# A change to a kernel

A Trainium2 kernel in raw Bass. Each change is traced through the code before it is run; then its result is given, and at the end why.

## The inputs

From the reference program:

~~~python
D_MODEL = 1024
BATCH = 1
SEQ = 512
DEPTH = 1
CHUNK = 64
N_META = 16
Q_BLOCK = 128
EPS = 1e-6
ROPE_THETA = 10000.0
CONV_W = 256
CONV_K = 3
MLA_HEADS = 8
QK_NOPE = 64
QK_ROPE = 32
QK_HEAD = QK_NOPE + QK_ROPE
V_HEAD = 64
MLA_W = MLA_HEADS * V_HEAD
Q_RANK = 256
KV_RANK = 128
RET_HEADS = 4
RET_HEAD = 64
RET_W = RET_HEADS * RET_HEAD
D_MIX = CONV_W + MLA_W + RET_W
IN_SPLITS = (CONV_W, CONV_W, CONV_W, CONV_W, Q_RANK, KV_RANK, QK_ROPE, MLA_W, RET_W, RET_W, RET_W, RET_W)
D_IN = int(np.sum(IN_SPLITS))
IN_OFFSETS = tuple(int(o) for o in np.cumsum(IN_SPLITS)[:-1])
MEM_LEN = 256
GLA_HEADS = 4
GLA_DK = D_MODEL // 8
GLA_DV = D_MODEL // 4
GLA_GATE_RANK = 16
GLA_GATE_TEMP = 16.0
GLA_CHUNK = 64
DSA_HEADS = 8
DSA_KV_HEADS = 2
DSA_HEAD_DIM = 128
IDX_HEADS = 8
IDX_DIM = 64
IDX_TOPK_MAX = 256
MEM_HEADS = 4
MEM_HEAD_DIM = D_MODEL // 4
N_GROUPS = 4
EXPERTS_PER_GROUP = 4
N_EXPERTS = N_GROUPS * EXPERTS_PER_GROUP
EXPERT_TOPK = 2
D_EXPERT = D_MODEL // 4
def setup_inputs(seed=0):
    out = dict(first_inputs(seed))
    for name, value in second_inputs(seed + 1).items():
        if name != "x":
            out[name + "_2"] = value
    return out
def setup_inputs(seed=0):
    import zlib
    import numpy as np
    out = dict(_drawn_inputs(seed))
    spreads = {}
    factors = {'conv_b': 3.946,
     'q_a_norm': 5.877,
     'kv_a_norm': 3.555,
     'q_norm': 8.0,
     'k_norm': 4.273,
     'g_mem_2': 6.32,
     'gla_norm_2': 31.957,
     'dsa_q_norm_2': 28.918,
     'dsa_k_norm_2': 26.239,
     'idx_k_norm_2': 14.692,
     'mem_q_norm_2': 8.0,
     'mem_k_norm_2': 7.805,
     'b_r1_2': 61.921,
     'b_r2_2': 56.877,
     'b_gla_a2_2': 3.387,
     'g_ffn_2': 8.0}
    for name, (base, spread) in spreads.items():
        noise = np.random.default_rng([zlib.crc32(name.encode()), seed]).standard_normal(out[name].shape)
        drawn = base * np.exp(spread * noise) if base else spread * noise
        out[name] = jnp.asarray(drawn.astype(out[name].dtype))
    for name, factor in factors.items():
        out[name] = (out[name] * factor).astype(out[name].dtype)
    return out
~~~

## The kernel

This version passes the check below. Parts that the changes do not touch are left out, as marked.

~~~python
from contextlib import ExitStack
import numpy as np
import concourse.bass as bass
from concourse import mybir
F32 = mybir.dt.float32
F32R = mybir.dt.float32r
ALU = mybir.AluOpType
ACTF = mybir.ActivationFunctionType
X = mybir.AxisListType.X
P = 128
D = 1024
KC = D // P
SEQ = 512
NT = SEQ // P
N_META = 16
L = SEQ + N_META
EPS = 1e-6
CHUNK = 64
QKN, QKR, VH = 64, 32, 64
QKH = QKN + QKR
MLA_H = 8
RET_H, RET_D = 4, 64
MEM = 256
GLA_H, GLA_DV = 4, 256
# ... lines 25 to 28 left out
N_EXP = 16
# ... lines 30 to 55 left out
    def done(self, *keys):
        self.count[self.section] += 1
        for key in keys:
            assert key not in self.at, key
            self.at[key] = (self.section, self.count[self.section])
        return self.sems[self.section], 1
    def after(self, *key):
        section, value = self.known.get(key, (self.section, 1)) if not self.ends else self.known[key]
        return self.sems[section], value
    def end_of(self, section):
        return self.sems[section], self.ends.get(section, 1)
def weight_items(w):
    items = {}
    def add(name, src, cols, chunks=KC, per=2):
        n = sum(b - a for a, b in cols)
        units = []
        for k0 in range(0, chunks, per):
            pieces, at = [], 0
            for a, b in cols:
                pieces.append((at, at + b - a, src[P * k0:P * (k0 + per), a:b].rearrange("(k p) n -> p k n", p=P)))
                at += b - a
            units.append((list(range(k0, k0 + per)), n, pieces))
        items[name] = units
# ... lines 79 to 114 left out
    branch(2, w["w_o_mem_2"])
    for n in range(2):
# ... lines 117 to 122 stand in the diff
SMALL = ("k_rope", "small2")
BY_FEATURE = ("conv_a", "conv_b", "latent", "mla_z", "gla_q", "gla_k", "idx_q")
META_ROW = ("w_ukv0", "w_ukv1")
META_COLS = {"ret_qk": slice(256, 512), "ret_vz": slice(0, 256)}
# ... lines 127 to 152 left out
    order = [("mla_transposes", 0), ("mla_transposes", 1)]
# ... lines 154 to 175 left out
    last = item("w_out1")
# ... lines 177 to 179 left out
    for i, step in enumerate(these):
# ... lines 181 to 185 left out
def make_order():
    order = [("constants",), ("norm", "h")]
# ... lines 188 to 222 left out
    last = [[("part", "w_out21", u, b) for u in range(KC // 2)] for b in range(NT)]
    order += last[0]
    order += [last[1][0], ("r_turn", 0), last[1][1], ("r_stat", 0), ("r_logits", 0)] + last[1][2:]
    order += [last[2][0], ("r_turn", 1), last[2][1], ("r_stat", 1), ("r_logits", 1), ("route", 0)] + last[2][2:] + [("rank", 0)]
    order += [last[3][0], ("r_turn", 2), ("pos", 0), last[3][1], ("r_stat", 2), ("r_logits", 2), ("route", 1)] + last[3][2:]
    order += [("r_turn", 3), ("rank", 1), ("pos", 1), ("r_stat", 3), ("r_logits", 3), ("route", 2), ("rank", 2), ("pos", 2)]
# ... lines 229 to 235 stand in the diff
NORMS = {"h": "ln_w", "h2": "g_mix_2", "mem": "g_mem_2"}
def program(nc, w, out, known):
    order = make_order()
    items = weight_items(w)
    units, first_unit = [], {}
    for step in order:
# ... lines 242 to 244 left out
    x_rows = nc.dram_tensor("x_rows", (N_EXP * E_ROWS, D), F32, kind="Internal").ap()
    mem_keys = nc.dram_tensor("mem_keys", (P, 8 * MEM), F32, kind="Internal").ap()
    mem_vals = nc.dram_tensor("mem_vals", (P, 2 * D), F32, kind="Internal").ap()
    y_rows = nc.dram_tensor("y_rows", (N_EXP * E_ROWS, D), F32, kind="Internal").ap()
    with ExitStack() as ctx:
        base = 16512
        def sb(name, shape, at_kb, dt=F32):
            assert base + at_kb * 1024 + 4 * int(np.prod(shape[1:])) <= nc.sbuf_usable_end, name
            return nc.alloc_sbuf_tensor_at(name, shape, dt, offset=base + round(at_kb * 32) * 32)
        def semaphore(name):
            return ctx.enter_context(nc.semaphore(name))
        ps = ctx.enter_context(nc.psum_tensor("ps", [P, 8, 512], F32))
# ... lines 257 to 264 left out
        x1 = sb("x1", [P, NT, D], 113)
        gains = sb("gains", [P, 64], 129)
        ident = sb("ident", [P, P], 129.25)
# ... lines 268 to 272 left out
        sm = sb("sm", [P, 4, 32], 134)
        SC = 134.5
# ... lines 275 to 378 left out
        xs_over = sb("xs_over", [P, NT, D], 48)
        zeros_over = sb("zeros_over", [P, D], 64)
        xrT = sb("xrT", [P, 2, KC, P], SC + 57.5)
        RS = SC + 65.5
# ... lines 383 to 389 left out
        base16 = sb("base16", [P, 16], RS + 3.0625)
        rank = sb("rank", [P, 4], RS + 3.125)
        r_hot = sb("r_hot", [P, NT, 16], RS + 3.25)
        r_one = sb("r_one", [P, NT, 16], RS + 3.5)
        r_at = sb("r_at", [P, NT, 16], RS + 3.75)
        rt = sb("rt", [P, 16, 16], RS + 4)
        r_e4 = sb("r_e4", [P, NT, 16], RS + 5)
        pos = sb("pos", [P, NT, 2], RS + 5.25, mybir.dt.uint32)
        over = sb("over", [P, 1], RS + 5.3125, mybir.dt.int32)
        count = sb("count", [P, 1], RS + 5.34375)
        share = sb("share", [P, 2, 4], RS + 5.375)
        rs_sq = sb("rs_sq", [P, 4, 4], RS + 5.40625)
        xe = sb("xe", [P, X_BUFS, D], 81)
        xeT = sb("xeT", [P, 2, KC, P], 93)
        ye = sb("ye", [P, 2, D], 101)
# ... lines 405 to 411 stand in the diff
        gla_in = semaphore("gla_in")
        mem_landed = semaphore("mem_landed")
        mem_spilled, mem_back = semaphore("mem_spilled"), semaphore("mem_back")
        route_in = semaphore("route_in")
        gu_in = [semaphore(f"gu_in{i}") for i in range(E_SETS)]
        dn_in = [semaphore(f"dn_in{i}") for i in range(E_SETS)]
        xe_in = [semaphore(f"xe_in{i}") for i in range(X_BUFS)]
        ye_out = [semaphore(f"ye_out{i}") for i in range(2)]
        scattered = semaphore("scattered")
        filled, straight = semaphore("filled"), semaphore("straight")
        over_start, over_filled = semaphore("over_start"), semaphore("over_filled")
# ... lines 423 to 428 stand in the diff
            total[g % RAW_SLOTS] += 16 * len(pieces)
            landed.append(total[g % RAW_SLOTS])
        const_in = semaphore("const_in")
        mask_in = semaphore("mask_in")
        gains_in = [semaphore(f"gains_in{i}") for i in range(2)]
        zeroed = semaphore("zeroed")
        x_in = semaphore("x_in")
        rope_in = semaphore("rope_in")
        decay_in = semaphore("decay_in")
        stored = semaphore("stored")
        LAST = "combined"
        sections = sections_of(order)
        PE = Progress(nc, ctx, "tensor", sections, known)
        ACT = Progress(nc, ctx, "scalar", sections, known)
        DVE = Progress(nc, ctx, "vector", sections, known)
# ... lines 444 to 490 left out
        def expert_rows(rows, e, b=0):
            return rows.rearrange("(r e) d -> e r d", e=N_EXP)[e, P * b:P * b + P, :]
# ... lines 493 to 502 left out
        def load_up(eng, e, s, landed):
            for i, name in enumerate(("w_gate_2", "w_up_2")):
                eng.dma_start(gu[s][:, i, :, :], w[name][0, e].rearrange("(p k) n -> p k n", k=KC)).then_inc(landed, 16)
        def load_down(eng, e, s, landed):
            eng.dma_start(dn[s][:, :, :], w["w_down_2"][0, e].rearrange("(p c) n -> p c n", c=2)).then_inc(landed, 16)
# ... lines 508 to 586 left out
        def _(sp):
# ... lines 588 to 615 left out
            fill_at = range(first_unit["ret_vz"], first_unit["w_out1"] + 4)
            names = {first_unit[name] + u: (name, u) for name in first_unit for u in range(n_units(name))}
            for g, (chunks, n, pieces) in enumerate(units):
# ... lines 619 to 621 left out
                for a, b, src in pieces:
                    sp.dma_start(slot[:, :, a:b], src).then_inc(w_landed[g % RAW_SLOTS], 16)
# ... lines 624 to 631 stand in the diff
                    if names[g] == ("gla_v0", 0):
                        sp.wait_ge(*ACT.after("mkT", KC - 1))
# ... lines 634 to 646 left out
            for e in range(X_BUFS):
                sp.dma_start(xe[:, e, :], expert_rows(x_rows, e)).then_inc(xe_in[e], 16)
# ... lines 649 to 651 left out
            for e in range(N_EXP + 1):
                if e + E_SETS < N_EXP:
                    sp.wait_ge(*PE.after("up", e))
                    load_up(sp, e + E_SETS, e % E_SETS, gu_in[e % E_SETS])
                if e + X_BUFS < N_EXP:
                    sp.wait_ge(*PE.after("xT", e, 1))
                    sp.dma_start(xe[:, e % X_BUFS, :], expert_rows(x_rows, e + X_BUFS)).then_inc(xe_in[e % X_BUFS], 16)
                if e == 0:
                    continue
# ... lines 661 to 672 stand in the diff
            pool.memset(g_rows[:, :], 0.0).then_inc(zeroed, 1)
# ... lines 674 to 678 left out
            def split_low(upto):
                for g in range(fill[0], upto):
# ... lines 681 to 683 left out
                    hi, lo = split_slot(g)
                    pool.tensor_tensor(lo[:, 0:a], raw[:, g % RAW_SLOTS, 0:a], hi[:, 0:a].bitcast(F32),
                                       ALU.subtract).then_inc(*POOL.done(("w_lo", g)))
                fill[0] = max(fill[0], upto)
            def mla_norm_keys(t):
# ... lines 689 to 692 left out
                pool.tensor_tensor(x3, x3, ss[0:rows, 4, at:at + 8].unsqueeze(2).to_broadcast([rows, MLA_H, QKH]),
                                   ALU.mult).then_inc(*POOL.done(("hn1", "k", t)))
                pool.wait_ge(*POOL.after("hn1", "k", t))
                pool.tensor_tensor(x3, x3, qk_gain[0:rows, 1, :].unsqueeze(1).to_broadcast([rows, MLA_H, QKH]),
# ... lines 697 to 703 stand in the diff
                    for i in range(2):
# ... lines 705 to 714 stand in the diff
                        pool.dma_start(expert_rows(x_rows, e, b), zeros_over[:, :]).then_inc(over_filled, 16)
                    pool.wait_ge(over_filled, 16 * len(OVER))
                    for t in range(NT):
                        for i in range(2):
# ... lines 719 to 742 stand in the diff
                elif step == "barrier":
                    barrier(pool, a[0])
                    POOL.section = a[0]
                elif step == "route_start":
                    pool.wait_ge(*PE.after("m_O", NT * MEM_H - 1))
                    pool.memset(all_ones[:, :], float(N_EXP)).then_inc(*POOL.done(("all_ones",)))
# ... lines 749 to 752 left out
                elif step == "pos":
# ... lines 754 to 759 stand in the diff
            readers = {b: [] for b in range(8)}
            def claim(bank, *who):
                for engine, key in readers[bank]:
                    pe.wait_ge(*engine.after(*key))
                readers[bank] = list(who)
# ... lines 765 to 1109 left out
            def mem_values(j):
                h, t = divmod(j, NT)
                pe.wait_ge(*ACT.after("m_PT", j))
                for c in range(2):
# ... lines 1114 to 1116 left out
                    for b in range(2):
                        mm = pe.matmul(ps[:, bank, P * t:P * t + P], mv[:, b, 2 * P * h + P * c:2 * P * h + P * (c + 1)],
                                       m_probT[:, j % 2, P * b:P * b + P], start=(b == 0), stop=(b == 1))
                mm.then_inc(*PE.done(("m_O", j)))
            def r_turn(t):
# ... lines 1122 to 1124 left out
                for k in range(KC):
                    tr = pe.transpose(ps[:, 4 + k // 4, P * (k % 4):P * (k % 4) + P], x1[:, t, P * k:P * k + P], ident[:, :])
                tr.then_inc(*PE.done(("xrT", t)))
            def r_logits(t):
# ... lines 1129 to 1132 left out
                for k in range(KC):
                    mm = pe.matmul(ps[:, 6, 20 * t:20 * t + 20], xrT[:, t % 2, k, :], w_rg[:, k, :], start=(k == 0),
                                   stop=(k == KC - 1), skip_group_check=True)
# ... lines 1136 to 1142 stand in the diff
                    pe.wait_ge(*DVE.after("pos0", i - 1))
                pe.wait_ge(*DVE.after("r_hot", i))
                for t in BLOCKS[i]:
                    for b in range(t + 1):
                        mm = pe.matmul(ps[:, 7, 16 * t:16 * t + 16], (before_t if b == t else all_ones)[:, :], r_hot[:, b, :],
                                       start=(b == 0), stop=(b == t), skip_group_check=True)
                mm.then_inc(*PE.done(("ranked", i)))
                if i == len(BLOCKS) - 1:
                    claim(6, (DVE, ("over",)))
                    for t in range(NT):
                        mm = pe.matmul(ps[:, 6, 80:96], all_ones[:, :], r_hot[:, t, :], start=(t == 0), stop=(t == NT - 1),
                                       skip_group_check=True)
                    mm.then_inc(*PE.done(("counts",)))
            def x_turn(e):
# ... lines 1157 to 1159 left out
                for k in range(KC):
                    tr = pe.transpose(ps[:, k // 4, P * (k % 4):P * (k % 4) + P], xe[:, e % X_BUFS, P * k:P * k + P], ident[:, :])
                    if k % 4 == 3:
                        tr.then_inc(*PE.done(("xT", e, k // 4)))
            def up_product(bank, s, i):
                for k in range(KC):
                    mm = pe.matmul(ps[:, bank, :], xeT[:, i, k, :], gu[s][:, :, k, :], start=(k == 0), stop=(k == KC - 1))
                return mm
            def down_product(s, i):
                for n in range(2):
                    for c in range(2):
                        mm = pe.matmul(ps[:, 5 + n, :], hidT[:, i, P * c:P * c + P], dn[s][:, c, 512 * n:512 * n + 512],
                                       start=(c == 0), stop=(c == 1))
                return mm
            def turned(i):
                for c in range(2):
                    tr = pe.transpose(ps[:, 4, P * c:P * c + P], hid[:, i, P * c:P * c + P], ident[:, :])
                return tr
            def up(e):
# ... lines 1179 to 1182 left out
                up_product(2 + e % 2, e % E_SETS, e % 2).then_inc(*PE.done(("up", e)))
            def turn(e):
                claim(4, (ACT, ("hidT", e)))
                pe.wait_ge(*DVE.after("hid", e))
# ... lines 1187 to 1199 stand in the diff
                            tr = pe.transpose(ps[:, k // 4, P * (k % 4):P * (k % 4) + P], xe[:, 0, P * k:P * k + P], ident[:, :])
# ... lines 1201 to 1211 stand in the diff
                pe.wait_ge(zeroed, 2)
# ... lines 1213 to 1222 left out
            def mix_ret():
                for c in range(4, 6):
                    bank = 6 + c % 2
                    claim(bank, (DVE, ("mix_lo", 2 + c)))
                    for t in range(NT):
                        pe.wait_ge(*DVE.after("y_ret", t))
                        tr = pe.transpose(ps[:, bank, P * t:P * t + P], y_ret[:, t, P * (c - 4):P * (c - 3)], ident[:, :])
                    tr.then_inc(*PE.done(("mixT", 2 + c)))
            pe.wait_ge(const_in, 48)
            for step, *a in order:
# ... lines 1233 to 1301 left out
                elif step == "x_turn":
                    x_turn(*a)
                elif step == "up":
                    up(*a)
                elif step == "turn":
                    turn(*a)
                elif step == "down":
# ... lines 1309 to 1314 stand in the diff
        @block.scalar
        def _(act):
# ... lines 1317 to 1501 left out
            def r_stat(t):
# ... lines 1503 to 1508 left out
                nc.scalar.activation(xs_ffn[:, t, :].rearrange("r (k p) -> r k p", k=KC), x1[:, t, :].rearrange("r (p k) -> r k p", k=KC),
                                     ACTF.Copy, scale=rs_sq[:, 2, t:t + 1]).then_inc(*ACT.done(("xs_ffn", t)))
            def r_weights():
                act.wait_ge(*DVE.after("r_g"))
                nc.scalar.activation(rt[:, 2, :], rt[:, 2, :], ACTF.Exp).then_inc(*ACT.done(("r_eg",)))
                act.wait_ge(*DVE.after("r_d"))
                nc.scalar.activation(rt[:, 9, 0:4], rt[:, 9, 0:4], ACTF.Exp).then_inc(*ACT.done(("r_ed",)))
            def up(e):
                act.wait_ge(*PE.after("up", e))
# ... lines 1518 to 1521 left out
            def turn(e):
                act.wait_ge(*PE.after("turn", e))
# ... lines 1524 to 1538 stand in the diff
                                             scale=rs_sq[:, 2, t:t + 1]).then_inc(over_start, 1)
                    for i in range(len(OVER)):
                        act.wait_ge(over_pe, 4 * i + 2)
                        nc.scalar.activation(e_silu[:, 0, :], ps[:, 2, 0:D_EXP], ACTF.Silu).then_inc(over_act, 1)
                        act.wait_ge(over_pe, 4 * i + 3)
                        nc.scalar.activation(hidT[:, 0, :], ps[:, 4, 0:D_EXP], ACTF.Copy).then_inc(over_act, 1)
                with act.Else():
                    nc.scalar.activation(e_silu[0:1, 0, 0:1], ones[0:1, 0:1], ACTF.Copy).then_inc(straight, 1)
# ... lines 1547 to 1683 left out
            def route_start():
                act.wait_ge(*PE.after("m_O", NT * MEM_H - 1))
                act.dma_start(r_bias[:, 0:4], w["b_r1_2"][0].partition_broadcast(P)).then_inc(route_in, 16)
                act.dma_start(r_bias[:, 4:20], w["b_r2_2"][0].partition_broadcast(P)).then_inc(route_in, 16)
                act.dma_start(w_r[:, :, 0:4], w["w_r1_2"][0].rearrange("(k p) n -> p k n", p=P)).then_inc(route_in, 16)
# ... lines 1689 to 1694 stand in the diff
                act.wait_ge(*PE.after("T", "h", "meta"))
# ... lines 1696 to 1750 left out
            def mix_ret():
                for c in range(4, 6):
                    act.wait_ge(*PE.after("mixT", 2 + c))
                    nc.scalar.activation(mix_hi[:, 2 + c, :], ps[:, 6 + c % 2, :], ACTF.Copy,
                                         scale=col("ret_norm")).then_inc(*ACT.done(("mix_hi", 2 + c)))
            steps = {"mla_sums": mla_sums, "mla_scores": mla_scores, "mla_turn": mla_turn, "ret_start": ret_start,
                     "ret_values": ret_values, "ret_norm": ret_norm, "mix_mla": mix_mla, "mix_ret": mix_ret, "gla_low": gla_low, "gla_decays": gla_decays,
                     "gla_turn": gla_turn, "gla_values": gla_values, "mix": mix, "idx_key": idx_key,
# ... lines 1759 to 1765 stand in the diff
            for step, *a in order:
                if step == "part" and a[0].startswith("gate") and a[1] == a[2] == 0:
# ... lines 1768 to 1772 left out
                    c = D * b + 512 * n
                    act.dma_start(gate_bias[:, n, :], w["b_gate_2"][0, c:c + 512].partition_broadcast(P)).then_inc(bias_in[n], 16)
# ... lines 1775 to 1806 left out
        def _(dve):
# ... lines 1808 to 2135 left out
            def linked(tag):
                step_at = [0]
                def link(ins, *names):
                    step_at[0] += 1
                    ins.then_inc(*DVE.done((tag, step_at[0]), *names))
                    dve.wait_ge(*DVE.after(tag, step_at[0]))
                return link
            def r_start():
# ... lines 2144 to 2150 stand in the diff
            def r_stat(t):
                dve.wait_ge(*ACT.after("r_ss", t))
                mean(("r", t), rs_sq[:, 1, t:t + 1], rs_sq[:, 0, t:t + 1], D)
# ... lines 2154 to 2158 left out
            def route(i):
                ts = BLOCKS[i]
                n, a, b = len(ts), ts[0], ts[-1] + 1
                link = linked(("route", i))
# ... lines 2163 to 2188 left out
            def place(i):
                ts = BLOCKS[i]
                n, a, b = len(ts), ts[0], ts[-1] + 1
                link = linked(("pos", i))
# ... lines 2193 to 2195 left out
                link(dve.tensor_tensor(r_one[:, a:b, :], r_one[:, a:b, :], r_at[:, a:b, :], ALU.mult))
                link(dve.tensor_tensor(r_at[:, a:b, :], r_hot[:, a:b, :], r_at[:, a:b, :], ALU.mult))
                link(dve.tensor_reduce(rt[:, 13, a:b], r_one[:, a:b, :], X, ALU.add))
                link(dve.tensor_reduce(rt[:, 14, a:b], r_at[:, a:b, :], X, ALU.add))
                dve.tensor_copy(pos[:, a:b, 0], rt[:, 13, a:b]).then_inc(*DVE.done(("pos0", i)))
                dve.tensor_tensor(pos[:, a:b, 1], rt[:, 14, a:b], rt[:, 13, a:b], ALU.subtract).then_inc(*DVE.done(*[("pos", t) for t in ts]))
            def r_weights():
                link = linked("shares")
# ... lines 2204 to 2209 stand in the diff
                dve.tensor_tensor(rt[:, 9, 0:4], rt[:, 10, 0:4], rt[:, 5, 0:4], ALU.subtract).then_inc(*DVE.done(("r_d",)))
                dve.wait_ge(*ACT.after("r_eg"))
                link(dve.tensor_reduce(rt[:, 13, 0:4], four[2], X, ALU.add))
                dve.wait_ge(*ACT.after("r_ed"))
                link(dve.tensor_scalar(rt[:, 12, 0:4], rt[:, 9, 0:4], 1.0, None, ALU.add))
# ... lines 2215 to 2220 stand in the diff
            def gated(i, bank):
# ... lines 2222 to 2224 left out
            def x_turn(e):
                for half in range(2):
                    dve.wait_ge(*PE.after("xT", e, half))
                    if e >= 2:
                        dve.wait_ge(*PE.after("up", e - 2))
                    x_turned(e % 2, half).then_inc(*DVE.done(("xeT", e, half)))
            def up(e):
                dve.wait_ge(*ACT.after("e_silu", e))
                if e >= 2:
                    dve.wait_ge(*PE.after("turn", e - 2))
# ... lines 2235 to 2240 stand in the diff
            def overflow():
                register = overflow_flag(dve, "dve")
                with dve.If_ne(register, 0):
                    for i in range(len(OVER)):
                        dve.wait_ge(over_pe, 4 * i + 1)
# ... lines 2246 to 2248 left out
                        gated(0, 2).then_inc(over_dve, 1)
# ... lines 2250 to 2265 stand in the diff
                    dve.wait_ge(*DVE.after("cu", b))
# ... lines 2267 to 2397 left out
            steps = {"top_round": top_round, "norm": norm, "norm_scale": norm_scale, "conv": conv, "latent_sums": latent_sums, "mla_sums": mla_sums,
                     "mla_norm": mla_norm, "mla_scores": mla_scores, "mla_turn": mla_turn, "mla_values": mla_values,
                     "ret_scores": ret_scores, "mla_prob": mla_prob, "ret_norm": ret_norm, "mix_mla": mix_mla, "mix_ret": mix_ret, "gla_decays": gla_decays,
                     "gla_turn": gla_turn, "gla_update": gla_update, "gla_rstd": gla_rstd, "mix": mix, "idx_key": idx_key,
# ... lines 2402 to 2408 stand in the diff
                    dve.wait_ge(*PE.after("gains"))
# ... lines 2410 to 2428 left out
                elif step == "barrier":
# ... lines 2430 to 2436 stand in the diff
        for engine, p in (("tensor", PE), ("scalar", ACT), ("vector", DVE), ("gpsimd", POOL)):
            known[engine] = p.at
            known[engine + " ends"] = p.count
def constants():
    f = np.float32
    pos = np.arange(L, dtype=f)
    def tables(dim):
        inv = f(1.0) / (f(10000.0) ** (np.arange(0, dim, 2, dtype=f) / f(dim)))
# ... lines 2445 to 2453 left out
    cm, sm = tables(QKR)
# ... lines 2455 to 2460 left out
    mm = np.arange(N_META)[:, None]
    decay_m = np.stack([np.exp(g * (c + N_META - mm)) for g in log_g]) * RET_D ** -0.5
    j, i = np.arange(P)[:, None], np.arange(P)[None, :]
    return {
        "c_ident": np.eye(P, dtype=f),
        "c_gla_mask": ((j // CHUNK == i // CHUNK) & (i >= j)).astype(f),
        "c_dsa_mask": np.where(i <= j, 0.0, MASKED).astype(f),
        "c_mla_mask": np.where((np.arange(P)[:, None] < CHUNK) & (np.arange(L)[None, :] >= L - CHUNK), MASKED, 0.0).astype(f),
        "c_rope": rope.astype(f),
# ... lines 2470 to 2475 stand in the diff
def kernel(**inputs):
    import concourse.bacc as bacc
    from concourse.bass_utils import run_bass_kernel_spmd
    arrays = {name: np.ascontiguousarray(a) for name, a in inputs.items()}
# ... lines 2480 to 2492 left out
~~~

## The check

Each version is built for the chip and then run in the instruction-level simulator with its race detector on. The run must end, and the outputs must be finite and agree with the reference within bounds. A version can fail by a data race, a semaphore race, a deadlock, NaN or inf, wrong values, a read of memory that it has not written, or a refusal by the build. The simulator fills memory that was never written with NaN and refuses most reads of bytes that still belong to an earlier tile.

## Change 1, to the kernel above

~~~diff
--- before.py
+++ after.py
@@ -117,6 +117,8 @@
         add(f"w_out2{n}", w["w_out_2"][0], [(512 * n, 512 * n + 512)])
     return items
 E_SETS = 6
+LAST_E = (N_EXP - 2, N_EXP - 1)
+ROW_BANKS = (0, 1, 2, 3, 4, 7, 5, 6)
 E_ROWS = 4 * P
 X_BUFS = 3
 BLOCKS = ((0, 1), (2,), (3,))
@@ -229,7 +231,9 @@
     order += [("r_weights",), ("x_turn", 0)]
     for e in range(N_EXP):
         order += [("up", e)] + [("x_turn", e + 1)] * (e + 1 < N_EXP) + [("down", e - 1)] * (e > 0) + [("turn", e)]
-    order += [("down", N_EXP - 1), ("overflow",), ("combine",)]
+        if e in (2, 5):
+            order += [("last_hot", e // 4)]
+    order += [("overflow",), ("gather",), ("add", 0), ("down", N_EXP - 1), ("add", 1), ("add", 2), ("add", 3), ("last_rows",)]
     return order
 def sections_of(order):
     return ["start"] + [step[1] for step in order if step[0] == "barrier"]
@@ -405,7 +409,17 @@
         hid = sb("hid", [P, 2, D_EXP], 109)
         e_silu = sb("e_silu", [P, 2, D_EXP], 111)
         hidT = sb("hidT", [P, 2, D_EXP], RS + 5.5)
-        yg = sb("yg", [P, 2 * NT, D], 0)
+        yg = sb("yg", [P, 2 * NT, D], SC + 33.5)
+        yl_hi = sb("yl_hi", [P, 2, D], SC, F32R)
+        yl_lo = sb("yl_lo", [P, 2, D], SC + 8, F32R)
+        oh = [sb("oh0", [P, 2, P], 80), sb("oh1", [P, 2, P], SC + 16)]
+        ohT = [sb("ohT0", [P, SEQ], 131.75, F32R), sb("ohT1", [P, SEQ], RS, F32R)]
+        slots = sb("slots", [P, P], 129.75)
+        tl = sb("tl", [P, 24], 133.75)
+        slot_share = sb("slot_share", [P, 2], 133.875)
+        pos_main = sb("pos_main", [P, NT, 2], 133.90625, mybir.dt.uint32)
+        pos_over = sb("pos_over", [P, NT, 2], 133.9375, mybir.dt.uint32)
+        pmf = sb("pmf", [P, 2, 4], 133.96875)
         gu = [sb(f"gu{i}", [P, 2, KC, D_EXP], at) for i, at in enumerate((SC + 33.5, 48, SC + 17.5, 0, 24, SC))]
         dn = [sb(f"dn{i}", [P, 2, D], at) for i, at in enumerate((SC + 49.5, 64, 72, 16, 40, SC + 57.5))]
         bias_in = [semaphore(f"bias_in{i}") for i in range(2)]
@@ -423,6 +437,7 @@
         gathered = [semaphore(f"gathered{t}") for t in range(NT)]
         over_x, over_w, over_y = semaphore("over_x"), semaphore("over_w"), semaphore("over_y")
         over_pe, over_act, over_dve = semaphore("over_pe"), semaphore("over_act"), semaphore("over_dve")
+        over_g, over_added = semaphore("over_g"), semaphore("over_added")
         w_landed = [semaphore(f"w_landed{i}") for i in range(RAW_SLOTS)]
         landed, total = [], [0] * RAW_SLOTS
         for g, (_, _, pieces) in enumerate(units):
@@ -624,8 +639,10 @@
                 if g in fill_at:
                     if g == fill_at[0]:
                         sp.wait_ge(zeroed, 3)
-                    for e in range(N_EXP * (g - fill_at[0]) // len(fill_at), N_EXP * (g - fill_at[0] + 1) // len(fill_at)):
-                        sp.dma_start(x_rows[P * e:P * e + P, :].rearrange("r (a n) -> r a n", n=256),
+                    n_fill = N_EXP + len(LAST_E)
+                    for e in range(n_fill * (g - fill_at[0]) // len(fill_at), n_fill * (g - fill_at[0] + 1) // len(fill_at)):
+                        rows = x_rows[P * e:P * e + P, :] if e < N_EXP else expert_rows(y_rows, LAST_E[e - N_EXP])
+                        sp.dma_start(rows.rearrange("r (a n) -> r a n", n=256),
                                      zeros[:, :].unsqueeze(1).to_broadcast([P, 4, 256])).then_inc(filled, 16)
                 if g in names:
                     first_sets(*names[g])
@@ -661,12 +678,14 @@
                 if e - 1 + E_SETS < N_EXP:
                     sp.wait_ge(*PE.after("down", e - 1))
                     load_down(sp, e - 1 + E_SETS, (e - 1) % E_SETS, dn_in[(e - 1) % E_SETS])
+                if e - 1 in LAST_E:
+                    continue
                 sp.wait_ge(*ACT.after("ye", e - 1))
                 sp.wait_ge(*DVE.after("ye", e - 1))
                 sp.dma_start(expert_rows(y_rows, e - 1), ye[:, (e - 1) % 2, :]).then_inc(ye_out[(e - 1) % 2], 16)
             for t in range(NT):
                 sp.wait_ge(*DVE.after("x", LAST, t))
-                sp.dma_start(out[0, P * t:P * (t + 1), :], x1[:, t, :]).then_inc(stored, 16)
+                sp.dma_start(out[0, P * t:P * (t + 1), :], yg[:, 2 * t, :]).then_inc(stored, 16)
             sp.wait_ge(stored, 16 * NT)
         @block.gpsimd
         def _(pool):
@@ -697,7 +716,7 @@
                                    ALU.mult).then_inc(*POOL.done(("hn2", "k", t)))
             def scatter(ts):
                 if ts[0] == 0:
-                    pool.wait_ge(filled, 16 * N_EXP)
+                    pool.wait_ge(filled, 16 * (N_EXP + len(LAST_E)))
                 for t in ts:
                     pool.wait_ge(*ACT.after("xs_ffn", t))
                     pool.wait_ge(*DVE.after("pos", t))
@@ -705,10 +724,9 @@
                         pool.indirect_dma_start(x_rows, bass.IndirectOffsetOnAxis(ap=pos[:, t, i:i + 1], axis=0),
                                                 xs_ffn[:, t, :], None).then_inc(scattered, 16)
             def overflow():
-                for i in range(2):
-                    pool.wait_ge(ye_out[i], 16 * (N_EXP // 2))
                 register = overflow_flag(pool, "pool")
                 with pool.If_ne(register, 0):
+                    pool.wait_ge(*PE.after("down", N_EXP - 2))
                     pool.memset(zeros_over[:, :], 0.0).then_inc(over_start, 1)
                     pool.wait_ge(over_start, NT + 1)
                     for e, b in OVER:
@@ -719,24 +737,34 @@
                             pool.indirect_dma_start(x_rows, bass.IndirectOffsetOnAxis(ap=pos[:, t, i:i + 1], axis=0),
                                                     xs_over[:, t, :], None).then_inc(over_filled, 16)
                     pool.wait_ge(over_filled, 16 * (len(OVER) + 2 * NT))
+                    for i in range(2):
+                        pool.wait_ge(ye_out[i], 16 * (LAST_E[0] // 2))
                     for i, (e, b) in enumerate(OVER):
                         if i:
                             pool.wait_ge(over_y, 16 * i)
                         pool.dma_start(xe[:, 0, :], expert_rows(x_rows, e, b)).then_inc(over_x, 16)
                         if b == 1:
-                            load_up(pool, e, 0, over_w)
-                            load_down(pool, e, 0, over_w)
+                            load_up(pool, e, 4, over_w)
+                            load_down(pool, e, 4, over_w)
                         pool.wait_ge(over_dve, 3 * i + 3)
                         pool.dma_start(expert_rows(y_rows, e, b), ye[:, 0, :]).then_inc(over_y, 16)
                     pool.wait_ge(over_y, 16 * len(OVER))
-                    gather(y_rows)
+                    for t in range(NT):
+                        if t:
+                            pool.wait_ge(over_added, 2 * t)
+                        for i in range(2):
+                            pool.indirect_dma_start(xs_over[:, i, :], None, y_rows,
+                                                    bass.IndirectOffsetOnAxis(ap=pos_over[:, t, i:i + 1], axis=0)).then_inc(over_g, 16)
                 with pool.Else():
-                    gather(y_rows[0:N_EXP * P, :])
-            def gather(rows):
+                    pool.memset(zeros_over[0:1, 0:1], 0.0).then_inc(straight, 1)
+            def gather():
+                for i in range(2):
+                    pool.wait_ge(ye_out[i], 16 * (LAST_E[0] // 2))
+                pool.wait_ge(*PE.after("down", LAST_E[0] - 2))
                 for t in range(NT):
                     for i in range(2):
-                        pool.indirect_dma_start(yg[:, 2 * t + i, :], None, rows,
-                                                bass.IndirectOffsetOnAxis(ap=pos[:, t, i:i + 1], axis=0)).then_inc(gathered[t], 16)
+                        pool.indirect_dma_start(yg[:, 2 * t + i, :], None, y_rows[0:N_EXP * P, :],
+                                                bass.IndirectOffsetOnAxis(ap=pos_main[:, t, i:i + 1], axis=0)).then_inc(gathered[t], 16)
             for step, *a in order:
                 if step == "mla_norm":
                     mla_norm_keys(a[0])
@@ -754,6 +782,8 @@
                     scatter(BLOCKS[a[0]])
                 elif step == "overflow":
                     overflow()
+                elif step == "gather":
+                    gather()
         n_gain_dmas = len(GAINS) // 2 + 1
         @block.tensor
         def _(pe):
@@ -1136,7 +1166,7 @@
                 mm.then_inc(*PE.done(("rl", t)))
             def rank_rows(i):
                 if i == 0:
-                    pe.wait_ge(route_in, 16 * 7)
+                    pe.wait_ge(route_in, 16 * 8)
                     pe.wait_ge(*POOL.after("all_ones"))
                     claim(7, (DVE, ("pos0", len(BLOCKS) - 1)))
                 else:
@@ -1187,13 +1217,41 @@
                 turned(e % 2).then_inc(*PE.done(("turn", e)))
             def down(e):
                 pe.wait_ge(dn_in[e % E_SETS], 16 * (e // E_SETS + 1))
-                claim(5, (ACT, ("ye", e)))
-                claim(6, (DVE, ("ye", e)))
+                claim(5, *([(DVE, ("yl", e))] if e in LAST_E else [(ACT, ("ye", e))]))
+                claim(6, *([(DVE, ("yl", e))] if e in LAST_E else [(DVE, ("ye", e))]))
                 pe.wait_ge(*ACT.after("hidT", e))
                 down_product(e % E_SETS, e % 2).then_inc(*PE.done(("down", e)))
+            def last_hot(i):
+                pe.wait_ge(*DVE.after("oh", i))
+                claim(7, (DVE, ("slot_share", i)))
+                for t in range(NT):
+                    mm = pe.matmul(ps[:, 7, 0:1], oh[t // 2][:, t % 2, :], tl[:, 8 + 2 * t + i:9 + 2 * t + i], start=(t == 0),
+                                   stop=(t == NT - 1))
+                mm.then_inc(*PE.done(("slot_share", i)))
+                claim(7, (ACT, ("ohT", i)))
+                for t in range(NT):
+                    tr = pe.transpose(ps[:, 7, P * t:P * t + P], oh[t // 2][:, t % 2, :], ident[:, :])
+                tr.then_inc(*PE.done(("ohT", i)))
+            def last_rows():
+                for i in range(2):
+                    pe.wait_ge(*ACT.after("ohT", i))
+                    for t in range(NT):
+                        for n in range(2):
+                            bank = ROW_BANKS[2 * t + n]
+                            if i == 0:
+                                claim(bank)
+                                pe.wait_ge(*DVE.after("yl", LAST_E[0]))
+                            else:
+                                pe.wait_ge(*DVE.after("yl", LAST_E[1]))
+                            cols = slice(512 * n, 512 * n + 512)
+                            pe.matmul(ps[:, bank, :], ohT[i][:, P * t:P * t + P], yl_hi[:, i, cols], start=(i == 0), stop=False)
+                            mm = pe.matmul(ps[:, bank, :], ohT[i][:, P * t:P * t + P], yl_lo[:, i, cols], start=False, stop=(i == 1))
+                            if i == 1:
+                                mm.then_inc(*PE.done(("rows", t, n)))
             def overflow():
                 register = overflow_flag(pe, "pe")
                 with pe.If_ne(register, 0):
+                    pe.wait_ge(*DVE.after("yl", LAST_E[0]))
                     for i, (e, b) in enumerate(OVER):
                         pe.wait_ge(over_x, 16 * (i + 1))
                         for k in range(KC):
@@ -1201,11 +1259,12 @@
                         tr.then_inc(over_pe, 1)
                         pe.wait_ge(over_dve, 3 * i + 1)
                         pe.wait_ge(over_w, 48 * (e + 1))
-                        up_product(2, 0, 0).then_inc(over_pe, 1)
+                        up_product(2, 4, 0).then_inc(over_pe, 1)
                         pe.wait_ge(over_dve, 3 * i + 2)
                         turned(0).then_inc(over_pe, 1)
                         pe.wait_ge(over_act, 2 * i + 2)
-                        down_product(0, 0).then_inc(over_pe, 1)
+                        down_product(4, 0).then_inc(over_pe, 1)
+                    pe.wait_ge(over_added, 2 * NT)
                 with pe.Else():
                     pe.matmul(ps[0:1, 7, 0:1], ones[:, 0:1], ones[:, 0:1], start=True, stop=True).then_inc(straight, 1)
             def latent_sums():
@@ -1309,6 +1368,10 @@
                     down(*a)
                 elif step == "overflow":
                     overflow()
+                elif step == "last_hot":
+                    last_hot(*a)
+                elif step == "last_rows":
+                    last_rows()
                 elif step == "barrier":
                     barrier(pe, a[0])
                     PE.section = a[0]
@@ -1524,15 +1587,25 @@
                 if e >= 2:
                     act.wait_ge(*PE.after("down", e - 2))
                 nc.scalar.activation(hidT[:, e % 2, :], ps[:, 4, 0:D_EXP], ACTF.Copy).then_inc(*ACT.done(("hidT", e)))
+            def last_hot(i):
+                act.wait_ge(*PE.after("ohT", i))
+                nc.scalar.activation(ohT[i][:, :], ps[:, 7, :], ACTF.Copy).then_inc(*ACT.done(("ohT", i)))
             def down(e):
                 act.wait_ge(*PE.after("down", e))
+                if e in LAST_E:
+                    i = LAST_E.index(e)
+                    act.wait_ge(*DVE.after("slot_share", i))
+                    for n in range(2):
+                        nc.scalar.activation(yl_hi[:, i, 512 * n:512 * n + 512], ps[:, 5 + n, :], ACTF.Copy,
+                                             scale=slot_share[:, i:i + 1]).then_inc(*ACT.done(("yl_hi", e, n)))
+                    return
                 if e >= 2:
                     act.wait_ge(ye_out[e % 2], 16 * (e // 2))
                 nc.scalar.activation(ye[:, e % 2, 0:512], ps[:, 5, :], ACTF.Copy).then_inc(*ACT.done(("ye", e)))
             def overflow():
                 register = overflow_flag(act, "act")
                 with act.If_ne(register, 0):
-                    act.wait_ge(*PE.after("down", N_EXP - 1))
+                    act.wait_ge(*PE.after("down", N_EXP - 2))
                     for t in range(NT):
                         nc.scalar.activation(xs_over[:, t, :].rearrange("r (k p) -> r k p", k=KC),
                                              x1[:, t, :].rearrange("r (p k) -> r k p", k=KC), ACTF.Copy,
@@ -1689,6 +1762,7 @@
                 act.dma_start(w_r[:, :, 4:20], w["w_r2_2"][0].rearrange("(k p) n -> p k n", p=P)).then_inc(route_in, 16)
                 act.dma_start(before_t[:, :], w["c_before"]).then_inc(route_in, 16)
                 act.dma_start(base16[:, :], w["c_base"].partition_broadcast(P)).then_inc(route_in, 16)
+                act.dma_start(slots[:, :], w["c_slots"].partition_broadcast(P)).then_inc(route_in, 16)
                 act.dma_start(g8[:, :], w["g_ffn_2"][0].rearrange("(p k) -> p k", k=KC)).then_inc(route_in, 16)
             def mla_sums():
                 act.wait_ge(*PE.after("T", "h", KC - 1))
@@ -1759,7 +1833,7 @@
                      "idx_scores": idx_scores, "dsa_prepare": dsa_prepare, "dsa_scale": dsa_scale, "dsa_scores": dsa_scores,
                      "dsa_turn": dsa_turn, "dsa_values": dsa_values, "mix_dsa": mix_dsa, "mem_prepare": mem_prepare, "mem_scale": mem_scale,
                      "mem_scores": mem_scores, "mem_turn_q": mem_turn_q, "mem_turn": mem_turn, "mem_values": mem_values, "route_start": route_start, "r_turn": r_turn, "r_stat": r_stat,
-                     "r_weights": r_weights, "up": up, "turn": turn, "down": down, "overflow": overflow}
+                     "last_hot": last_hot, "r_weights": r_weights, "up": up, "turn": turn, "down": down, "overflow": overflow}
             tables(LN_EXP)
             act.wait_ge(zeroed, 2)
             load_gains(act, 1)
@@ -2144,7 +2218,7 @@
                 for i in range(4):
                     dve.memset(rank[:, i:i + 1], 4.0 - i).then_inc(*DVE.done(("rank", i)))
                 dve.memset(rs_sq[:, :, :], 1.0).then_inc(*DVE.done(("r_ss0",)))
-                dve.wait_ge(route_in, 16 * 7)
+                dve.wait_ge(route_in, 16 * 8)
                 dve.tensor_tensor(w_rg[:, :, :], w_r[:, :, :], gains[:, GAINS["g_ffn_2"]:GAINS["g_ffn_2"] + KC].unsqueeze(2).to_broadcast([P, KC, 20]),
                                   ALU.mult).then_inc(*DVE.done(("w_rg",)))
                 dve.wait_ge(*DVE.after("w_rg"))
@@ -2204,6 +2278,13 @@
                 dve.wait_ge(*PE.after("counts"))
                 link(dve.tensor_reduce(count[:, :], ps[:, 6, 80:96], X, ALU.max))
                 dve.tensor_scalar(over[:, :], count[:, :], float(P * N_EXP), None, ALU.is_gt).then_inc(*DVE.done(("over",)))
+                link(dve.tensor_tensor(rt[:, 14, 0:4], rt[:, 14, 0:4], rt[:, 13, 0:4], ALU.subtract))
+                link(dve.tensor_scalar(pmf[:, :, :], rt[:, 13:15, 0:4], float(P * N_EXP), None, ALU.is_lt))
+                link(dve.scalar_tensor_tensor(pmf[:, :, :], rt[:, 13:15, 0:4], -float(LAST_E[1]), pmf[:, :, :], ALU.add, ALU.mult))
+                link(dve.tensor_scalar(pmf[:, :, :], pmf[:, :, :], float(LAST_E[1]), None, ALU.add))
+                dve.tensor_copy(pos_main[:, :, :].rearrange("p t i -> p i t"), pmf[:, :, :]).then_inc(*DVE.done(("pos_main",)))
+                link(dve.scalar_tensor_tensor(pos_over[:, :, :].rearrange("p t i -> p i t"), rt[:, 13:15, 0:4], float(LAST_E[1]),
+                                              pmf[:, :, :], ALU.add, ALU.subtract))
                 four = [rt[:, row, :].rearrange("p (t n) -> p t n", n=4) for row in range(16)]
                 dve.tensor_tensor(four[2], rl[:, :, 0:4], rt[:, 0, 0:4].unsqueeze(2).to_broadcast([P, NT, 4]),
                                   ALU.subtract).then_inc(*DVE.done(("r_g",)))
@@ -2215,6 +2296,23 @@
                 link(dve.tensor_tensor(rt[:, 12, 0:4], rt[:, 12, 0:4], rt[:, 13, 0:4], ALU.mult))
                 link(dve.reciprocal(share[:, 0, :], rt[:, 12, 0:4]))
                 link(dve.tensor_tensor(share[:, 1, :], share[:, 0, :], rt[:, 9, 0:4], ALU.mult))
+            def last_hot(i):
+                if i == 0:
+                    link = linked("last")
+                    picks = tl[:, 8:16].rearrange("p (t e) -> p t e", e=2)
+                    link(dve.tensor_tensor(tl[:, 0:4], share[:, 0, :], share[:, 1, :], ALU.subtract))
+                    link(dve.tensor_scalar(picks, r_one[:, :, LAST_E[0]:], 0.0, None, ALU.is_gt))
+                    link(dve.tensor_tensor(picks, picks, tl[:, 0:4].unsqueeze(2).to_broadcast([P, NT, 2]), ALU.mult))
+                    link(dve.tensor_tensor(picks, picks, share[:, 1, :].unsqueeze(2).to_broadcast([P, NT, 2]), ALU.add))
+                    link(dve.tensor_tensor(tl[:, 16:24].rearrange("p (t e) -> p t e", e=2), r_at[:, :, LAST_E[0]:],
+                                           base16[:, LAST_E[0]:].unsqueeze(1).to_broadcast([P, NT, 2]), ALU.subtract))
+                else:
+                    dve.wait_ge(*PE.after("ohT", i - 1))
+                for t in range(NT):
+                    hot = dve.tensor_scalar(oh[t // 2][:, t % 2, :], slots[:, :], tl[:, 16 + 2 * t + i:17 + 2 * t + i], None, ALU.is_equal)
+                hot.then_inc(*DVE.done(("oh", i)))
+                dve.wait_ge(*PE.after("slot_share", i))
+                dve.tensor_copy(slot_share[:, i:i + 1], ps[:, 7, 0:1]).then_inc(*DVE.done(("slot_share", i)))
             def x_turned(i, half):
                 return dve.tensor_tensor(xeT[:, i, 4 * half:4 * half + 4, :], ps[:, half, :].rearrange("p (k n) -> p k n", k=4),
                                          g8[:, 4 * half:4 * half + 4].unsqueeze(2).to_broadcast([P, 4, P]), ALU.mult)
@@ -2235,6 +2333,15 @@
                 gated(e % 2, 2 + e % 2).then_inc(*DVE.done(("hid", e)))
             def down(e):
                 dve.wait_ge(*PE.after("down", e))
+                if e in LAST_E:
+                    i = LAST_E.index(e)
+                    for n in range(2):
+                        cols = slice(512 * n, 512 * n + 512)
+                        dve.wait_ge(*ACT.after("yl_hi", e, n))
+                        lo = dve.scalar_tensor_tensor(yl_lo[:, i, cols], ps[:, 5 + n, :], slot_share[:, i:i + 1],
+                                                      yl_hi[:, i, cols].bitcast(F32), ALU.mult, ALU.subtract)
+                    lo.then_inc(*DVE.done(("yl", e)))
+                    return
                 if e >= 2:
                     dve.wait_ge(ye_out[e % 2], 16 * (e // 2))
                 dve.tensor_copy(ye[:, e % 2, 512:1024], ps[:, 6, :]).then_inc(*DVE.done(("ye", e)))
@@ -2250,16 +2357,29 @@
                         dve.wait_ge(over_pe, 4 * i + 4)
                         dve.tensor_copy(ye[:, 0, 0:512], ps[:, 5, :])
                         dve.tensor_copy(ye[:, 0, 512:1024], ps[:, 6, :]).then_inc(over_dve, 1)
+                    for t in range(NT):
+                        dve.wait_ge(over_g, 32 * (t + 1))
+                        for i in range(2):
+                            dve.scalar_tensor_tensor(x1[:, t, :], xs_over[:, i, :], share[:, i, t:t + 1], x1[:, t, :], ALU.mult,
+                                                     ALU.add).then_inc(over_added, 1)
+                            dve.wait_ge(over_added, 2 * t + i + 1)
                 with dve.Else():
                     dve.memset(count[:, :], 0.0).then_inc(straight, 1)
-            def combine():
+            def add(t):
+                dve.wait_ge(gathered[t], 32)
+                y = yg[:, 2 * t, :]
+                dve.scalar_tensor_tensor(y, y, share[:, 0, t:t + 1], x1[:, t, :], ALU.mult, ALU.add).then_inc(*DVE.done(("x", "first", t)))
+                dve.wait_ge(*DVE.after("x", "first", t))
+                dve.scalar_tensor_tensor(y, yg[:, 2 * t + 1, :], share[:, 1, t:t + 1], y, ALU.mult,
+                                         ALU.add).then_inc(*DVE.done(("x", "second", t)))
+            def last_rows():
                 for t in range(NT):
-                    dve.wait_ge(gathered[t], 32)
-                    dve.scalar_tensor_tensor(x1[:, t, :], yg[:, 2 * t, :], share[:, 0, t:t + 1], x1[:, t, :], ALU.mult,
-                                             ALU.add).then_inc(*DVE.done(("x", "first", t)))
-                    dve.wait_ge(*DVE.after("x", "first", t))
-                    dve.scalar_tensor_tensor(x1[:, t, :], yg[:, 2 * t + 1, :], share[:, 1, t:t + 1], x1[:, t, :], ALU.mult,
-                                             ALU.add).then_inc(*DVE.done(("x", LAST, t)))
+                    dve.wait_ge(*DVE.after("x", "second", t))
+                    for n in range(2):
+                        y = yg[:, 2 * t, 512 * n:512 * n + 512]
+                        dve.wait_ge(*PE.after("rows", t, n))
+                        dve.tensor_tensor(y, ps[:, ROW_BANKS[2 * t + n], :], y,
+                                          ALU.add).then_inc(*DVE.done(*([("x", LAST, t)] if n else [("x", "left", t)])))
             def conv():
                 for b in range(2):
                     y = cy[:, b, :]
@@ -2402,7 +2522,7 @@
                      "idx_scores": idx_scores, "dsa_scale": dsa_scale, "dsa_scores": dsa_scores,
                      "mix_dsa": mix_dsa, "mem_scale": mem_scale, "mem_scores": mem_scores,
                      "mem_values": mem_values, "r_stat": r_stat, "r_logits": r_logits, "route": route, "pos": place, "r_weights": r_weights,
-                     "x_turn": x_turn, "up": up, "down": down, "overflow": overflow, "combine": combine}
+                     "x_turn": x_turn, "up": up, "down": down, "overflow": overflow, "last_hot": last_hot, "add": add, "last_rows": last_rows}
             for step, *a in order:
                 if step == "constants":
                     dve.memset(ss[:, 0:3, 0:NT + 1], 1.0).then_inc(*DVE.done(("ss0", "h")))
@@ -2430,7 +2550,7 @@
                     barrier(dve, a[0])
                     DVE.section = a[0]
                     if a[0] == "dsa":
-                        dve.wait_ge(filled, 16 * N_EXP)
+                        dve.wait_ge(filled, 16 * (N_EXP + len(LAST_E)))
                 elif step == "route_start":
                     dve.wait_ge(*PE.after("m_O", NT * MEM_H - 1))
                     r_start()
@@ -2470,6 +2590,7 @@
         "c_decay": decay.astype(f),
         "c_decay_m": decay_m.astype(f),
         "c_base": np.arange(N_EXP, dtype=f),
+        "c_slots": N_EXP * np.arange(P, dtype=f),
         "c_before": N_EXP * (j < i).astype(f),
         "c_scan": np.tile((np.arange(SEQ) % CHUNK != 0).astype(f), (P, 1)),
     }
~~~

### Trace

1. The diff in order.
- New constants `LAST_E = (14, 15)` and `ROW_BANKS`. The order gains `last_hot` after e = 2 and e = 5, and its tail becomes overflow, gather, add 0, down 15, add 1 to 3, last_rows.
- `yg` moves from 0 to SC+33.5. `yl_hi`, `yl_lo`, `oh`, `ohT`, `slots`, `tl`, `slot_share`, `pos_main`, `pos_over` and `pmf` are new, as are semaphores `over_g` and `over_added`.
- SP: 18 zero fills instead of 16, stores of experts 14 and 15 skipped, output taken from `yg[:, 2 * t, :]`.
- Pool: `filled` wait raised. In overflow the leading `ye_out` waits go, weight set 0 becomes 4, a second gather is added, and the Else becomes a memset. `gather` is its own step.
- PE, ACT, DVE: `last_hot`, new `down` for the last experts, `last_rows`, `add`, overflow changes, and `route_in` 7 to 8. Constant `c_slots` is added.

2. Fill counts. SP issues 16 x_rows fills and two y_rows fills, for experts 14 and 15. The split `n_fill * k // len` covers 0 to 17 once. Scatter and the dsa wait both ask for 16 * 18 = 288, which agrees. `route_in` gains one DMA, 8 * 16 = 128, with both printed waiters changed.

3. Layout in KiB from base, with SC = 134.5 and RS = 200. A `gu` takes 16 and a `dn` takes 8.
- gu0 is 168..184, dn0 184..192 and dn5 192..200. `yg` is 32 KiB, 168..200, exactly over those three.
- Experts by set: 12 in set 0, 13 in 1, 14 in 2, 15 in 3, 10 in 4, 11 in 5.
- `gather` waits PE `("down", 12)`, which ends dn0 and, by PE order, gu0 and dn5. The new `yg` home is free by then.
- `yl_hi` 134.5..142.5 and `yl_lo` 142.5..150.5 lie over gu5, whose last reader is up(11). They are written after down(14) and down(15), so this holds.
- oh1 is 150.5..151.5, between gu5 and gu2 at 152. oh0 is 80..81, between dn2 and xe. The small tiles from 133.75 to 134 do not overlap each other. Earlier occupants of 129.75..134, and what ohT1 covers at RS, are in omitted lines.

4. Positions. `pmf` is 1 where the row is below 2048, then (p - 15) * mask + 15. A main row keeps p and an overflow row becomes 15. `pos_over` is p + 15 - pmf, so 15 for main rows and p otherwise. Row 15 is expert 15 block 0, zero filled. Experts 14 and 15 also gather zeros from y_rows and are added through `last_rows`, so nothing is counted twice. Reads of `rt` row 13 precede its reuse through `link`. Whether a later `route` disturbs earlier columns of rows 13 and 14 stands in omitted lines.

5. Gather counts. `ye_out[i]` must reach 16 * 7 = 112. Stores of experts 0 to 13 give seven per parity. `gathered[t]` gets two DMAs, 32, and `add` waits 32. No deadlock shows: add(0) needs experts up to 13, while PE can run down(15) without it. `pos_main` is ordered before the Pool gather because PE down(12) depends on later DVE increments.

6. `last_hot`. For i = 0 DVE builds the one-hot tiles, PE waits `("oh", 0)`, multiplies into bank 7 column 0, and `claim(7, ...)` waits for `slot_share` before the transposes. For i = 1 DVE first waits PE `("ohT", 0)`, so `oh` is free, and PE waits for ACT's `ohT` copy. These close.

7. `last_rows`. For i = 0, `claim(bank)` waits the recorded readers; banks 5 and 6 wait `("yl", 15)` when t = 3. Each bank starts once, accumulates four products and stops at i = 1. DVE waits `("rows", t, n)` before reading the bank. Eight different banks serve t = 0..3, n = 0..1. The output wait on `("x", LAST, t)` matches the n = 1 key.

8. Overflow, taken branch. Pool waits PE down(14) before `pool.memset(zeros_over[:, :], 0.0)`. `zeros_over` is at 64, inside dn1 (64..72), last used by down(13), and `xs_over` 48..64 is gu1, also expert 13. Set 4 is idle after expert 10, and expert 15 uses set 3 and index 1 of `hid` and `hidT`. `over_added` reaches 2 * NT = 8 and PE waits for 8. This branch is guarded.

9. Overflow, other branch. The new line is `pool.memset(zeros_over[0:1, 0:1], 0.0).then_inc(straight, 1)`. Does anything hold it until dn1 is dead?
- The block began with `for i in range(2): pool.wait_ge(ye_out[i], 16 * (N_EXP // 2))`, which kept Pool behind all sixteen experts. Those lines are removed.
- The replacement wait on down(14) is inside `pool.If_ne`, so the Else does not pass it.
- The wait list in `gather` comes after the step.
- The preceding printed Pool work is `scatter(BLOCKS[2])`, which finishes issuing near the start of the expert phase. The flag is computed by DVE in `r_weights`, before up(0).
- `overflow_flag` itself is in omitted lines. The printed changes put the down waits beside it in the Pool and ACT taken branches, and no printed line gives it an expert-end wait.

10. The bytes hit. Partition 0, first word at 64 KiB is `dn[1][0, 0, 0]`, weights of experts 1, 7 and 13. SP loads dn1 for expert 7 after down(1) and for expert 13 after down(7), and PE reads it in down(1), down(7) and down(13). Pool's memset is tied to none of them on the printed lines. The Trainium skill's architecture page says engines are independent and ordered only by semaphores, and that unsynchronised access to the same memory is a real hazard. A late landing would also zero one weight.

11. The Else neighbours on other engines: ACT's word in `e_silu[:, 0]` comes after DVE's gated read of expert 14, through the later turn and hidT chain. PE's word in bank 7 comes after ACT's `ohT` copy by that same chain. DVE's `count` is its own. Only Pool's choice of target is live memory.

12. Weighing. The mapping, the counts, the bank use and the taken branch hold on the printed lines. The unguarded Pool memset into dn1 runs when no expert overflows, early in the expert phase, against weight DMAs and PE reads. It would be reported before any value comparison. The forecast is a data race, with the omitted `overflow_flag` as the remaining doubt.

Verdict before the run: it fails with a data race (chance of passing: 14 in 100).

### Result

The version read memory that it had not written, or went out of bounds.

~~~text
RuntimeError: Attempt to read data for sbuf tensor dn1_213 (id: 170) accessed memory that's potentially conflicting with
  - zeros_over_166 (line 257, 
~~~

## Trying a fix

Steps 9 and 10 found it: the read of `dn1` meets `zeros_over`, the word of Pool's Else memset; the message is cut after line 257. The write needs a dead target: `pmf`, last read for `pos_over`, before `("r_g",)`. Waiting for down(14) instead would hold back `gather`.

~~~diff
--- before.py
+++ after.py
@@ -757,5 +757,6 @@
                                                     bass.IndirectOffsetOnAxis(ap=pos_over[:, t, i:i + 1], axis=0)).then_inc(over_g, 16)
                 with pool.Else():
-                    pool.memset(zeros_over[0:1, 0:1], 0.0).then_inc(straight, 1)
+                    pool.wait_ge(*DVE.after("r_g"))
+                    pool.memset(pmf[0:1, 0, 0:1], 0.0).then_inc(straight, 1)
             def gather():
                 for i in range(2):
~~~

`pmf` takes 32 bytes at 133.96875, and DVE issues `r_g` only after `link` has waited for `pos_over`, so the memset follows every use of the tile. `r_weights` needs nothing from Pool's overflow step, so the wait should close, and `straight` keeps its count. The remaining risk is a second fault that the first one hid, in rows 13 and 14 of `rt` or in the left-out tiles under the new ones. Chance of passing: 77 in 100.

The patched version passed the check.

The run bears out that with the write moved from `zeros_over` to `pmf` the check ends clean, and no second fault showed; it was not run on a chip. The patch cures the overwrite, and the wait on `("r_g",)` orders the new write after DVE's uses of `pmf`. No part of the change is given up. The write and its wait were tested only together. Pool's Else could also write `zeros_over` after waiting for `down(14)`.

## Why change 1 failed

The rule comes from the check's statement: most reads of bytes that still belong to an earlier tile are refused. Before the change, Pool waited for 128 on each `ye_out` semaphore before the branch, and its Else only gathered, so nothing there wrote under live weights. Which of experts 1, 7 and 13 met the word is not printed. A chip would be exposed too (not run): a memset between load and read puts zero in one live weight.

The trace in hindsight. Steps 9 and 10 reached the exact line, the missing waits and the shared word. Step 12 had the right write but forecast the wrong report, "a data race". The stated check also refuses most reads of bytes that still belong to an earlier tile. Step 10 even noted that a late landing "would also zero one weight", which places the write between the load and the read. The two `sb(...)` offsets, 64 for both, and the three experts that use set 1 were printed, so the ownership refusal could have been weighed beside the race. Which of the two reports comes first is not settled by the printed code. The passing run of the patched version agrees with step 12 that the mapping, the counts and the bank use hold on the path without overflow; it does not test the taken branch.

To carry over. When a change removes a wait or gives a branch a dummy write, check that the written bytes are dead on that path; if they lie under a differently named live buffer, weigh the simulator's refusal of the next read as well as a race.
